# A change to a kernel

A Trainium2 kernel in raw Bass. Each change is traced through the code before it is run; then its result is given, and at the end why.

## The inputs

From the reference program:

~~~python
D_MODEL = 1024
BATCH = 1
SEQ = 1024
DEPTH = 1
DEC_BATCH = 8
DEC_SEQ = 4
PAST_LEN = 8192
PAGE_SIZE = 128
H_A = 4
DV_A = D_MODEL // H_A
DK_A = DV_A // 2
QK_A = H_A * DK_A
CONV_W = 4
H_B = 4
DV_B = D_MODEL // H_B
DK_B = DV_B // 2
QK_B = H_B * DK_B
GLA_RANK = 16
GLA_TAU = 16.0
CHUNK = 64
D_FF = ((8 * D_MODEL // 3 + 255) // 256) * 256
EPS = 1e-6
SPLIT_SIZES = (2 * QK_A, H_A * DV_A, H_A * DV_A, H_A, H_A,
               QK_B, QK_B, H_B * DV_B, H_B * DV_B, GLA_RANK,
               D_MODEL, D_MODEL)
N_IN = 2 * QK_A + 2 * H_A * DV_A + 2 * H_A + 2 * QK_B + 2 * H_B * DV_B + GLA_RANK + 2 * D_MODEL
kernel_name = "hybrid_mlstm_gla_adaln_step"
_drawn_inputs = setup_inputs
def setup_inputs(seed: int = 0) -> dict:
    key = jax.random.key(seed)
    ks = jax.random.split(key, 32)
    nrm = jax.random.normal
    D = D_MODEL
    inp = {}
    inp["x_prompt"] = nrm(ks[0], (BATCH, SEQ, D), jnp.float32)
    inp["x_sample"] = nrm(ks[1], (DEC_BATCH, DEC_SEQ, D), jnp.float32)
    inp["state_conv"] = nrm(ks[2], (DEPTH, DEC_BATCH, CONV_W - 1, 2 * QK_A), jnp.float32)
    inp["state_C"] = 0.1 * nrm(ks[3], (DEPTH, DEC_BATCH, H_A, DK_A, DV_A), jnp.float32)
    inp["state_n"] = nrm(ks[4], (DEPTH, DEC_BATCH, H_A, DK_A), jnp.float32)
    inp["state_m"] = 0.5 * nrm(ks[5], (DEPTH, DEC_BATCH, H_A), jnp.float32)
    inp["state_S"] = (DK_B ** -0.5) * nrm(ks[6], (DEPTH, DEC_BATCH, H_B, DK_B, DV_B), jnp.float32)
    inp["c_prompt"] = nrm(ks[7], (BATCH, D), jnp.float32)
    inp["c_sample"] = nrm(ks[8], (DEC_BATCH, D), jnp.float32)
    inp["g_norm1"] = 1.0 + 0.05 * nrm(ks[9], (DEPTH, D), jnp.float32)
    inp["g_norm2"] = 1.0 + 0.05 * nrm(ks[10], (DEPTH, D), jnp.float32)
    inp["w_ada"] = 0.5 * D ** -0.5 * nrm(ks[11], (DEPTH, D, 6 * D), jnp.float32)
    inp["b_ada"] = 0.02 * nrm(ks[12], (DEPTH, 6 * D), jnp.float32)
    inp["w_in"] = D ** -0.5 * nrm(ks[13], (DEPTH, D, N_IN), jnp.float32)
    inp["conv_w"] = 0.5 * nrm(ks[14], (DEPTH, CONV_W, 2 * QK_A), jnp.float32)
    inp["conv_b"] = 0.02 * nrm(ks[15], (DEPTH, 2 * QK_A), jnp.float32)
    inp["b_igate"] = 0.1 * nrm(ks[16], (DEPTH, H_A), jnp.float32)
    inp["b_fgate"] = jnp.linspace(3.0, 6.0, H_A, dtype=jnp.float32)[None, :] + 0.1 * nrm(ks[17], (DEPTH, H_A), jnp.float32)
    inp["g_head_a"] = 1.0 + 0.05 * nrm(ks[18], (DEPTH, H_A, DV_A), jnp.float32)
    inp["w_alpha"] = GLA_RANK ** -0.5 * nrm(ks[19], (DEPTH, GLA_RANK, QK_B), jnp.float32)
    inp["b_alpha"] = 2.0 + 0.1 * nrm(ks[20], (DEPTH, QK_B), jnp.float32)
    inp["g_head_b"] = 1.0 + 0.05 * nrm(ks[21], (DEPTH, H_B, DV_B), jnp.float32)
    inp["w_out"] = D ** -0.5 * nrm(ks[22], (DEPTH, D, D), jnp.float32)
    inp["w_ffn_gate"] = D ** -0.5 * nrm(ks[23], (DEPTH, D, D_FF), jnp.float32)
    inp["w_ffn_up"] = D ** -0.5 * nrm(ks[24], (DEPTH, D, D_FF), jnp.float32)
    inp["w_ffn_down"] = D_FF ** -0.5 * nrm(ks[25], (DEPTH, D_FF, D), jnp.float32)
    inp["g_final"] = 1.0 + 0.05 * nrm(ks[26], (D,), jnp.float32)
    return inp
def setup_inputs(seed=0):
    import zlib
    import numpy as np
    out = dict(_drawn_inputs(seed))
    spreads = {}
    factors = {'g_head_a': 7.318, 'g_head_b': 5.242, 'g_norm2': 3.851}
    for name, (base, spread) in spreads.items():
        noise = np.random.default_rng([zlib.crc32(name.encode()), seed]).standard_normal(out[name].shape)
        drawn = base * np.exp(spread * noise) if base else spread * noise
        out[name] = __import__('jax').numpy.asarray(drawn.astype(out[name].dtype))
    for name, factor in factors.items():
        out[name] = (out[name] * factor).astype(out[name].dtype)
    return out
~~~

## The kernel

This version passes the check below. Parts that the changes do not touch are left out, as marked.

~~~python
from contextlib import ExitStack
import concourse.bass as bass
from concourse import mybir
F32 = mybir.dt.float32
F32R = mybir.dt.float32r
BF16 = mybir.dt.bfloat16
U8 = mybir.dt.uint8
ALU = mybir.AluOpType
ACT = mybir.ActivationFunctionType
P = 128
D = 1024
KC = D // P
SEQ = 1024
NSEQ, SLEN = 8, 4
NS = NSEQ * SLEN
T = SEQ + NS
NC = SEQ // P
NT = NC + 1
H, DK, DV = 4, 128, 256
VX = DV + 1
W4 = 4
RANK = 16
FF = 2816
FT = FF // P
EPS = 1e-6
QSCALE = DK ** -0.5
TAU = 16.0
BIG = 1e30
NPC = 3
PC = T // NPC
NCOND = 1 + NSEQ
ZP = SEQ + W4 - 1
ZS = SLEN + W4 - 1
ZN = ZP + NSEQ * ZS
ZO = ZN - (W4 - 1)
KEEP = (W4 - 1) * NCOND
QK = H * DK
C_QA, C_KA = 0, QK
C_VA = 2 * QK
C_OA = C_VA + H * DV
C_IF = C_OA + H * DV
C_QB = C_IF + 2 * H
C_KB = C_QB + QK
C_VB = C_KB + QK
C_RB = C_VB + H * DV
C_LR = C_RB + H * DV
C_GA = C_LR + RANK
C_GB = C_GA + D
V_BADA = 0
V_G1 = V_BADA + 6 * KC
V_G2 = V_G1 + KC
V_CW = V_G2 + KC
V_CB = V_CW + W4 * KC
V_HA = V_CB + KC
V_HB = V_HA + KC
V_AL = V_HB + KC
NV = V_AL + H
LEVELS = [64, 32, 16, 8, 4, 2, 1]
NL = len(LEVELS) + 1
ROW_A, ROW_W, ROW_L = 0, 32, 64
def wait(e, sem, v):
    if not (isinstance(v, int) and v <= 0):
        e.wait_ge(sem, v)
class Steps:
    def __init__(self, engine, sem, per=0):
        self.e, self.sem, self.per, self.base, self.n, self.i = engine, sem, per, None, 0, 0
    def turn(self, i):
        if self.per:
            if self.base is None:
                self.base = self.n
            self.i, self.n = i, 0
    def value(self):
        return self.i * self.per + ((self.base or 0) + self.n)
    def did(self, ins):
        ins.then_inc(self.sem, 1)
        self.n += 1
        return self.n
    def link(self, ins):
        self.did(ins)
        self.e.wait_ge(self.sem, self.value())
def bc(ap, n):
    return ap.to_broadcast(list(ap.shape[:-1]) + [n])
def mid(ap, n):
    return ap.unsqueeze(1).to_broadcast([ap.shape[0], n, ap.shape[1]])
def setup_phase(nc, g, a):
    with ExitStack() as ctx:
        sb = lambda n, s, d=F32: ctx.enter_context(nc.sbuf_tensor(n, s, d))
        sem = lambda n: ctx.enter_context(nc.semaphore(n))
        NX = 4
        xs = sb("x_rows", [P, NX, D])
        X = sb("x_turned_rows", [P, KC, T])
# ... lines 92 to 95 left out
        NW, KH, NA = 3, 2, 4
# ... lines 97 to 104 left out
        NTMP = 4
# ... lines 106 to 118 left out
        SMALLB, ADAB = g.ps[4], g.ps[5]
        O_V, O_C, O_N, O_S = 0, P, P + KC * NCOND, P + KC * NCOND + NSEQ * H
        def turned(t, b):
            n = P if t < NC else NS
            return g.ps[(2 * t + b) % 4][:, :].rearrange("p (k t) -> p k t", t=P)[:, :, 0:n]
        JO = (0, 2, 1, 3)
        PARTS = [(0, 512), (512, 512), (SEQ, NS)]
        with nc.Block() as block:
            @block.sync
            def _(sp):
                def small(dst, src):
                    sp.dma_start(dst, src).then_inc(s_small, 16)
                small(vr[V_BADA:V_G1, :], a["b_ada"].rearrange("o (r c) -> (o r) c", c=P))
                small(vr[V_G1:V_G2, :], a["g_norm1"].rearrange("o (r c) -> (o r) c", c=P))
# ... lines 133 to 171 left out
                def keep(v, base, pattern, chan, fill=0.0, op=ge):
                    st.link(pool.affine_select(out=v, in_=v, compare_op=op, fill=fill, base=base,
                                               pattern=pattern, channel_multiplier=chan))
# ... lines 175 to 233 left out
                def ada_columns(j):
                    pe.wait_ge(s_arow, JO.index(j) + 1)
                    for n in range(4 * j, 4 * j + 4):
                        last = pe.transpose(ADAB[:, n * NCOND:(n + 1) * NCOND], ar[:, n * P:(n + 1) * P], g.ident[0:NCOND, 0:NCOND])
                    return last
# ... lines 239 to 299 left out
                def row(n):
                    dve.wait_ge(s_adau, KH * (n + 1))
                    dve.tensor_copy(ar[:, JO[n] * 512:(JO[n] + 1) * 512], g.ps[6 + n % 2][0:NCOND, :]).then_inc(s_arow, 1)
                def normed(k):
                    if k >= NTMP:
                        dve.wait_ge(s_lov if k % 2 else s_lo, (k - NTMP) // 2 + 1)
                    for b, (c0, m) in enumerate(PARTS):
                        ins = dve.tensor_tensor(tmp[:, k % NTMP, c0:c0 + m], X[:, k, c0:c0 + m], g.ps[b][:, 0:m], ALU.mult)
                    ins.then_inc(s_xn, 1)
                def affine(c):
                    dve.wait_ge(s_ada, c + 1)
                    four = slice(4 * c, 4 * c + 4)
                    for base in (0, KC):
                        n0 = base + 4 * c
                        st.did(dve.tensor_tensor(g.ada[:, n0:n0 + 4, :], ADAB[:, n0 * NCOND:(n0 + 4) * NCOND].rearrange("p (n c) -> p n c", c=NCOND),
                                                 bc(g.vec[:, n0:n0 + 4].unsqueeze(2), NCOND), ALU.add))
                    dve.wait_ge(s_dve, st.value())
                    st.link(dve.scalar_tensor_tensor(am[:, four, :], g.ada[:, KC + 4 * c:KC + 4 * c + 4, :], 1.0,
                                                     bc(g.vec[:, V_G1 + 4 * c:V_G1 + 4 * c + 4].unsqueeze(2), NCOND), ALU.add, ALU.mult))
                def lower(k):
                    dve.wait_ge(s_hi, k + 1)
                    dve.tensor_tensor(g.Hl[:, k, :], tmp[:, k % NTMP, :], g.Hh[:, k, :].bitcast(F32), ALU.subtract).then_inc(s_lov, 1)
                def shifted(k):
                    dve.wait_ge(s_xn, k + 1)
                    h = tmp[:, k % NTMP, :]
                    v = h[:, SEQ:T].rearrange("p (b r) -> p b r", r=SLEN)
                    st.did(dve.tensor_tensor(v, v, bc(am[:, k, 1:NCOND].unsqueeze(2), SLEN), ALU.mult))
                    st.did(dve.tensor_scalar(h[:, 0:SEQ], h[:, 0:SEQ], am[:, k, 0:1], g.ada[:, k, 0:1], ALU.mult, ALU.add))
                    dve.wait_ge(s_dve, st.value())
                    dve.tensor_tensor(v, v, bc(g.ada[:, k, 1:NCOND].unsqueeze(2), SLEN), ALU.add).then_inc(s_ht, 1)
# ... lines 330 to 354 left out
TILES = {"S": ["small", "q", "v0", "k", "v1"],
# ... lines 356 to 358 left out
NS_TILES, NW_TILES = len(TILES["S"]), len(TILES["A"])
COLUMN = {("A", "q"): (C_QB, DK), ("A", "k"): (C_KB, DK), ("A", "v"): (C_VB, DV), ("A", "o"): (C_OA, DV), ("A", "g"): (C_GA, DV),
          ("B", "q"): (C_QA, DK), ("B", "k"): (C_KA, DK), ("B", "v"): (C_VA, DV), ("B", "o"): (C_RB, DV), ("B", "g"): (C_GB, DV)}
CHAIN = [f"chunk{c}" for c in range(NC)]
SAMPLE = [f"sample{b}" for b in range(NSEQ)]
AT_SLOT = {
# ... lines 365 to 388 left out
USES = {"decay": 3, "scores": 3, "interq": 3, "keys": 3, "vt0": 3, "vt1": 3, "sample_out": 1, "turn0": 3, "turn1": 3,
        "alpha": 3, "rows_t": 3, **{s: 2 for s in CHAIN}, **{s: 1 for s in SAMPLE}, **{f"ada{q}": 1 for q in range(4)},
        **{f"level{l}": 1 + (l >= NL - 3) + (l == NL - 1) for l in range(NL)}}
def timeline(w):
    out, stages = [], sorted(AT_SLOT[w], key=lambda x: x[1])
    for s in range(6 * len(TILES[w])):
        out.append(("piece", s // 6, s // 3 % 2, s % 3))
        out += [(n,) for n, at in stages if at == s]
    assert len([x for x in out if len(x) == 1]) == len(stages)
    return out
TIMELINE = {w: timeline(w) for w in TILES}
USE = {w: {} for w in TILES}
NUSE = {}
# ... lines 402 to 408 left out
BEGUN = 1
NRB = 4
def uses_before(w, i, n):
    b = n % NRB
    mine = lambda w, m: sum(1 for x in range(m) if x % NRB == b)
    total, own = NUSE["S"], mine("S", NUSE["S"])
    if w == "S":
        return n, mine("S", n)
    total, own = total + i * (NUSE["A"] + NUSE["B"]), own + i * (mine("A", NUSE["A"]) + mine("B", NUSE["B"]))
    if w in "BL":
        total, own = total + NUSE["A"], own + mine("A", NUSE["A"])
    return total + n, own + mine(w, n)
def tile_index(w, i, l):
    return l if w == "S" else i * 2 * NW_TILES + (NS_TILES + l + (NW_TILES if w in "BL" else 0))
def after(w, i, l, h, by):
    l, h = l + (h + by) // 2, (h + by) % 2
    while l >= len(TILES[w]):
        l -= len(TILES[w])
        if w == "L":
            return None
        if w == "B":
            w, i = "A", i + 1
        else:
            w, i = ("A" if w == "S" else "L" if isinstance(i, int) and i == H - 1 else "B"), i
    return w, i, l, h
def static(i, per, k, n):
    assert per % n == 0
    return k % n, i * (per // n) + k // n
NEARLY = 5
RAW = 4
def w_half(w_in, w, i, l, h):
    name = TILES[w][l]
    base, step = COLUMN["B" if w in "SL" else w, name[0]]
    head = 0 if w == "S" else i + 1 if w == "B" and name[0] in "qkv" else i
    return w_in[:, 4 * h:4 * h + 4, bass.ds(head * step + (base + (P if name[1:] == "1" else 0)), P)]
def mixer_phase(nc, g, a, loops=True):
    with ExitStack() as ctx:
        sb = lambda n, s, d=F32: ctx.enter_context(nc.sbuf_tensor(n, s, d))
        sem = lambda n: ctx.enter_context(nc.semaphore(n))
        SPL = 2
# ... lines 449 to 451 left out
        Q = [g.early[:, 0, 0:T], sb("q_b", [P, T])]
        K = [g.early[:, 1, 0:T], sb("k_b", [P, T])]
        V = [sb("v_a", [P, NT, VX]), sb("v_b", [P, NT, VX])]
        VS, Z, CV = g.early[:, 2, 0:T], g.early[:, 3, :], g.early[:, 4, :]
        G = sb("gate", [P, 2, T])
        TG = sb("gate_t", [P, T])
        AT = sb("scores_t", [P, T])
        QD = sb("q_decayed", [P, T])
        KD = sb("k_decayed", [P, NT * P])
        TA = sb("temp_a", [P, T])
        TB = sb("temp_b", [P, T])
        ST = sb("sample_state", [P, NSEQ, VX])
        SS = sb("state", [P, 2, VX])
        M = sb("mix", [P, 2, T])
        HS = sb("sample_heads", [P, VX])
        QM = sb("q_masked", [P, NSEQ, NS])
# ... lines 468 to 508 left out
        def half(w, i, l, h):
            per = 4 * NW_TILES
            if w == "S":
                k, j = 2 * l + h, 0
            else:
                k, j = 2 * (NS_TILES + l + (NW_TILES if isB(w) else 0)) + h, i
            r, turns = static(j, per, k, RAW)
            s, _ = static(j, per, k, SPL)
            return r, s, turns, j * per + k
        def piece(w, i, l, c):
            per = 3 * 2 * NW_TILES
            if w == "S":
                k, j = 3 * l + c, 0
            else:
                k, j = 3 * (NS_TILES + l + (NW_TILES if isB(w) else 0)) + c, i
            return static(j, per, k, 4)
        def two(w, i, per=1, first=0):
            return i * (2 * per) + (first + (per if isB(w) else 0))
        def span(c):
            return c * PC, PC
        def wait_piece(e, w, i, l, c):
            if c < 2:
                t = tile_index(w, i, l)
                e.wait_ge(s_piece, t * 2 + (c + 1))
            else:
                e.wait_ge(s_used, half(w, i, l, 1)[3] + 1)
        def wait_evacuated(e, w, i, l):
            b, turns = piece(w, i, l, NPC - 1)
            e.wait_ge(s_pfree[b], turns + 1)
        def wait_use(e, w, i, n):
            e.wait_ge(s_full, uses_before(w, i, n)[0] + 1)
        def apart(e):
            e.nop(nofuse=True)
        def wait_read_use(e, w, i, n):
            e.wait_ge(s_free[n % NRB], uses_before(w, i, n)[1] + 1)
        def wait_read(e, w, i, stage):
            wait_read_use(e, w, i, USE[w][stage] + USES[stage] - 1)
        RB = lambda n: g.ps[4 + n % NRB]
        free = lambda n: s_free[n % NRB]
        PARTS = [(0, 512), (512, 512), (SEQ, NS)]
        def chunks(v):
            return v[:, 0:SEQ].rearrange("p (c t) -> p c t", t=P)
        HP = P // 2
        def halves(v, l, right):
            hs = LEVELS[l]
            return v.rearrange("p (n w) -> p n w", w=2 * hs)[:, :, hs * right:hs * (1 + right)]
        def seqs(v):
            return v[:, SEQ:T].rearrange("p (b t) -> p b t", t=SLEN)
        def run(engine, turn, body):
            body("S", 0)
            if loops:
                with engine.Fori(0, H - 1) as i:
                    body("A", i)
                    body("B", i)
            else:
                for i in range(H - 1):
                    body("A", i)
                    body("B", i)
            body("A", H - 1)
            body("L", H - 1)
        with nc.Block() as block:
            @block.sync
            def _(sp):
                def load_half(w, i, l, h):
                    r, _, turns, before = half(w, i, l, h)
                    sp.wait_ge(s_lo, before - (RAW - 1))
                    sp.dma_start(raw[:, r], w_half(w_in, w, i, l, h)).then_inc(s_w[r], 16)
                small = [(bif[:, 0:1], a["b_igate"].rearrange("o h -> h o")), (bif[:, 1:2], a["b_fgate"].rearrange("o h -> h o")),
                         (m0[:, :], a["state_m"][0].rearrange("b h -> h b")), (wal[64:64 + RANK, :], a["w_alpha"][0])]
                sp.nop().then_inc(s_sts, BEGUN)
                sp.nop().then_inc(s_mst, BEGUN)
                for dst, src in small:
                    sp.dma_start(dst, src, allow_slow_non_contiguous=True).then_inc(s_small, 16)
                def window(w, i):
                    for x in TIMELINE[w]:
# ... lines 584 to 588 left out
                        elif x[0].startswith("ada_load"):
                            q = int(x[0][-1])
                            n = two(w, i, 4) + q
                            wait_use(sp, w, i, USE[w][f"ada{q - 1}"] if q else 0)
                            sp.dma_start(wad[:, :, :], w_ada[:, :, bass.ds(n * P + 2 * D, P)]).then_inc(s_adl, 16)
                            if q == 0:
# ... lines 595 to 597 left out
                                src = a["state_S"] if isB(w) else a["state_C"]
                                sp.dma_start(ST[:, :, 0:DV], src[0, :, bass.ds(i, 1)].rearrange("b h d v -> d (h b) v")).then_inc(s_stl, 16)
                        elif x[0] == "level1" and w == "L":
                            wait_use(sp, w, i, USE[w]["level1"])
# ... lines 602 to 609 left out
                        elif x[0] == "rows_t":
                            sp.wait_ge(s_rows, 1)
                            sp.dma_start(a["m_p"][0].rearrange("o h -> h o"), me[:, 1, NC - 1:NC], allow_slow_non_contiguous=True).then_inc(s_small, 16)
                            sp.dma_start(a["m_s"][0].rearrange("b h -> h b"), me[:, 1, NC:2 * NC], allow_slow_non_contiguous=True).then_inc(s_small, 16)
                    if w == "L":
                        for j in range(2):
# ... lines 616 to 625 left out
            def _(pe):
                def mm_piece(w, i, l, h, c):
# ... lines 628 to 631 left out
                    if h == 0:
                        wait(pe, s_pfree[b], turns)
                    c0, n = span(c)
                    for m, (x, y) in enumerate(((Wh, g.Hh), (Wh, g.Hl), (Wl, g.Hh))):
# ... lines 636 to 648 left out
                    def use(n):
                        wait(pe, free(n), uses_before(w, i, n)[1])
                        return RB(n)
                    def full(ins):
                        ins.then_inc(s_full, 1)
                    def scores(n, kk, qq, samples=True):
                        for b in range(2):
                            bank = use(n + b)
                            for c in range(4 * b, 4 * b + 4):
                                last = pe.matmul(bank[:, (c % 4) * P:(c % 4 + 1) * P], kk[:, c * P:(c + 1) * P],
                                                 qq[:, c * P:(c + 1) * P], start=True, stop=True)
                            full(last)
                        if samples:
                            bank = use(n + 2)
                            apart(pe)
                            full(pe.matmul(bank[0:NS, 0:NS], kk[:, SEQ:T], qq[:, SEQ:T], start=True, stop=True))
                    def turned(n, src):
                        for b in range(2):
                            bank = use(n + b)
                            for c in range(4 * b, 4 * b + 4):
                                last = pe.transpose(bank[:, (c % 4) * P:(c % 4 + 1) * P], src[:, c * P:(c + 1) * P], g.ident[:, :])
                            full(last)
                        full(pe.transpose(use(n + 2)[0:NS, 0:P], src[:, SEQ:T], g.ident[:, :]))
# ... lines 672 to 779 left out
            def _(act):
                def split_hi(w, i, l, h):
                    r, s, turns, before = half(w, i, l, h)
                    act.wait_ge(s_w[r], turns * 16 + (16 + (32 if r < 2 else 0)))
                    wait(act, s_used, before - (SPL - 1))
                    act.activation(Wh[:, s], raw[:, r], ACT.Copy).then_inc(s_hi, 1)
                def evacuate(w, i, l, c):
                    name = TILES[w][l]
# ... lines 788 to 794 left out
                    conv = name in ("q", "k") and w in "SB"
                    if name == "small":
                        act.activation(M[0:H, 0, c0:c0 + n], src[0:H], ACT.Copy)
                        act.activation(M[0:H, 1, c0:c0 + n], src[32:32 + H], ACT.Copy)
                        last = act.activation(rows[64:64 + RANK, c0:c0 + n], src[64:64 + RANK], ACT.Copy)
                    elif conv:
                        if c == 0:
                            nth = (0 if w == "S" else i * 2 + 2) + (1 if name == "k" else 0)
                            wait(act, s_silu, nth)
                        last = act.activation(Z[:, W4 - 1 + c0:W4 - 1 + c0 + cut], src[:, 0:cut], ACT.Copy)
                        if last_c:
                            z = Z[:, ZP:ZN].rearrange("p (b t) -> p b t", t=ZS)[:, :, W4 - 1:ZS]
                            last = act.activation(z, src[:, cut:n].rearrange("p (b t) -> p b t", t=SLEN), ACT.Copy)
                    elif name in ("q", "k"):
                        last = act.activation((Q if name == "q" else K)[1][:, c0:c0 + n], src, ACT.Copy,
                                              scale=QSCALE if name == "q" else 1.0)
                    elif name[0] == "v":
                        last = act.activation(VS[:, c0:c0 + n], src, ACT.Copy)
                    elif name[0] == "o":
# ... lines 814 to 832 left out
                def window(w, i):
# ... lines 834 to 836 left out
                    for x in TIMELINE[w]:
# ... lines 838 to 863 left out
                        elif name in ("vt0", "vt1"):
                            j = int(name[2])
                            dst = V[0 if w in "SB" else 1]
                            for b in range(2):
                                wait_use(act, w, i, n + b)
                                act.activation(dst[:, 4 * b:4 * b + 4, j * P:(j + 1) * P],
                                               RB(n + b)[:, :].rearrange("p (c d) -> p c d", d=P), ACT.Copy).then_inc(free(n + b), 1)
                            wait_use(act, w, i, n + 2)
                            act.activation(dst[0:NS, NC, j * P:(j + 1) * P], RB(n + 2)[0:NS, 0:P], ACT.Copy).then_inc(free(n + 2), 1)
                        elif name == "decay":
                            act.wait_ge(s_warg, i + 1)
# ... lines 875 to 895 left out
                        elif name == "keys" and isB(w):
                            for b in range(2):
                                wait_use(act, w, i, n + b)
                                act.activation(KD[:, 512 * b:512 * b + 512], RB(n + b)[:, :], ACT.Copy).then_inc(free(n + b), 1)
                            wait_use(act, w, i, n + 2)
                            act.activation(KD[0:NS, SEQ:SEQ + P], RB(n + 2)[0:NS, 0:P], ACT.Copy).then_inc(free(n + 2), 1)
                        elif name in CHAIN or name == "sample_out":
                            c = CHAIN.index(name) if name in CHAIN else NC
# ... lines 904 to 906 left out
                            wait_use(act, w, i, u)
                            act.activation(dst, RB(u)[0:m, 0:vw], ACT.Copy).then_inc(s_hc, 1)
                            act.wait_ge(s_hc, two(w, i, NT) + (c + 1))
                            act.activation(RB(u)[0:m, 0:DV], RB(u)[0:m, 0:DV], ACT.Square,
# ... lines 911 to 914 left out
                def level_exp(act, w, i, l):
                    hs = LEVELS[l]
                    top = T if hs <= SLEN // 2 else SEQ
                    act.wait_ge(s_d, i * NL + (l + 1))
                    e = TB[:, 0:top].rearrange("p (n w) -> p n w", w=2 * hs)
                    act.activation(e[:, :, hs:2 * hs], e[:, :, hs:2 * hs], ACT.Exp, scale=1.0 / TAU)
                    act.activation(e[:, :, 0:hs], e[:, :, 0:hs], ACT.Exp, scale=-1.0 / TAU).then_inc(s_E, 1)
# ... lines 922 to 928 left out
                def split_lo(w, i, l, h):
                    _, s, _, before = half(w, i, l, h)
                    r = half(w, i, l, h)[0]
                    pool.wait_ge(s_hi, before + 1)
                    wait(pool, s_used, before - (SPL - 1))
                    pool.tensor_tensor(Wl[:, s], raw[:, r], Wh[:, s].bitcast(F32), ALU.subtract).then_inc(s_lo, 1)
# ... lines 935 to 974 left out
            def _(dve):
# ... lines 976 to 980 left out
                def conv(kt):
                    z = Z[:, ZP:ZN].rearrange("p (b t) -> p b t", t=ZS)
                    dve.memset(Z[:, 0:W4 - 1], 0.0)
                    dve.tensor_copy(z[:, :, 0:W4 - 1], g.sconvT[:, bass.ds(kt, 1), :].rearrange("p k (b j) -> p (k b) j", j=W4 - 1))
                    dve.tensor_copy(g.pk[:, bass.ds(kt, 1), 0:W4 - 1].rearrange("p k j -> p (k j)"), Z[:, SEQ:ZP])
                    link(dve.tensor_copy(g.pk[:, bass.ds(kt, 1), W4 - 1:KEEP].rearrange("p k (b j) -> p (k b) j", j=W4 - 1),
                                         z[:, :, SLEN:ZS]))
                    col = lambda v: g.vec[:, bass.ds(v + kt, 1)]
                    link(dve.tensor_scalar(CV[:, 0:ZO], Z[:, 0:ZO], col(V_CW), col(V_CB), ALU.mult, ALU.add))
                    did(dve.scalar_tensor_tensor(CV[:, 0:ZO], Z[:, 1:1 + ZO], col(V_CW + KC), CV[:, 0:ZO], ALU.mult, ALU.add))
                def taps(kt):
                    col = lambda v: g.vec[:, bass.ds(v + kt, 1)]
                    dve.wait_ge(s_dve, st.value())
                    link(dve.scalar_tensor_tensor(CV[:, 0:ZO], Z[:, 2:2 + ZO], col(V_CW + 2 * KC), CV[:, 0:ZO], ALU.mult, ALU.add))
                    dve.scalar_tensor_tensor(CV[:, 0:ZO], Z[:, 3:3 + ZO], col(V_CW + 3 * KC), CV[:, 0:ZO], ALU.mult, ALU.add).then_inc(s_cv, 1)
                def silu(m, dst, f):
                    dve.wait_ge(s_th, m)
                    link(dve.tensor_scalar(Z[:, 0:ZO], Z[:, 0:ZO], 1.0, 0.5 * f, ALU.add, ALU.mult))
                    dve.tensor_tensor(dst[:, 0:SEQ], Z[:, 0:SEQ], CV[:, 0:SEQ], ALU.mult)
                    tail = lambda v: v[:, ZP:ZN].rearrange("p (b t) -> p b t", t=ZS)[:, :, 0:SLEN]
                    dve.tensor_tensor(seqs(dst), tail(Z), tail(CV), ALU.mult).then_inc(s_silu, 1)
# ... lines 1002 to 1209 left out
                def level_diff(l, i):
                    hs = LEVELS[l]
                    top = T if hs <= SLEN // 2 else SEQ
                    b = TA[:, 0:top].rearrange("p (n w) -> p n w", w=2 * hs)
                    dve.tensor_tensor(TB[:, 0:top].rearrange("p (n w) -> p n w", w=2 * hs), b, bc(b[:, :, hs - 1:hs], 2 * hs),
                                      ALU.subtract).then_inc(s_d, 1)
                def rows_stage():
                    I, X, LF, B_, MM = M[0:H, 0, :], M[0:H, 1, :], AT[0:H, :], QD[0:H, :], TA[0:H, :]
# ... lines 1218 to 1249 left out
NBLK = FT // 2
def ffn_phase(nc, g, a, loops=True):
    with ExitStack() as ctx:
        sb = lambda n, s, d=F32: ctx.enter_context(nc.sbuf_tensor(n, s, d))
        sem = lambda n: ctx.enter_context(nc.semaphore(n))
        RING = 4
# ... lines 1256 to 1258 left out
        X = sb("x_t", [P, KC, T])
        NXR = 4
        OT = sb("y_rows", [P, NXR, D])
        SQ, SQT, TH, SG, AC = (g.early[:, m, 0:T] for m in range(NEARLY))
# ... lines 1263 to 1266 left out
        stm = sb("sample_temp", [P, NS])
# ... lines 1268 to 1270 left out
        GF = SQT
        def mixed(m):
            return g.early[:, m, 0:T] if m < NEARLY else Ah[:, (m - NEARLY) // 2, (m - NEARLY) % 2, :].bitcast(F32)
# ... lines 1274 to 1276 left out
        s_pf = [sem(f"f_bank_free{n}") for n in range(4)]
        s_ml, s_xl = [sem(f"mix_loaded{m}") for m in range(NEARLY, KC)], [sem(f"x_loaded{m}") for m in range(4)]
        s_mh, s_mlo, s_mlv = sem("mix_hi"), sem("mix_lo"), sem("mix_lo_by_vector")
        s_sq, s_sum, s_ms, s_rt, s_rd, s_rb = sem("squares_summed"), sem("norm2_sums"), sem("norm2_ms"), sem("norm2_sqrt"), sem("norm2_rows"), sem("norm2_bcast")
# ... lines 1281 to 1286 left out
        s_stm = sem("samples_gated")
# ... lines 1288 to 1293 left out
        LOOP = (NBLK - 1) // 2
        HALVES = {"out": 2, "proj": 8, "down": 4}
        PIECES = {"out": 3, "proj": 12, "down": 24}
        SIGNAL = {"out": 2, "proj": 8, "down": 22}
        class Place:
            def __init__(self, j, steps_before, in_turn):
                tot = lambda d, names: sum(d[x] for x in names)
                pre = ["out"] * KC + ["proj"]
                turn = ["proj", "down"] * 2
                n = lambda d: (tot(d, turn), tot(d, (pre if in_turn is not None else steps_before)) + tot(d, turn[:in_turn or 0]))
                self.j = j
                self.halves, self.pieces, self.fulls = n(HALVES), n(PIECES), n(SIGNAL)
            def half(self, k):
                per, base = self.halves
                s, turns = static(self.j, per, base + k, RING)
                return s, turns, self.j * per + (base + k)
            def piece(self, k):
                per, base = self.pieces
                return static(self.j, per, base + k, 4)
            def full(self, k):
                per, base = self.fulls
                return self.j * per + (base + k)
        def out_place(n):
            return Place(0, ["out"] * n, None)
        def run(engine, step):
            for n in range(KC):
                step("out", n, 0, out_place(n))
            step("norm2", 0, 0, None)
            step("proj", 0, 0, Place(0, ["out"] * KC, None))
            def turn(j):
                step("proj", j * 2 + 1, 1, Place(j, None, 0))
                step("down", j * 2, 0, Place(j, None, 1))
                step("proj", j * 2 + 2, 0, Place(j, None, 2))
                step("down", j * 2 + 1, 1, Place(j, None, 3))
            if loops:
                with engine.Fori(0, LOOP) as j:
                    turn(j)
            else:
                for j in range(LOOP):
                    turn(j)
            step("down", NBLK - 1, 0, Place(LOOP, None, 0))
        def source(kind, b, k):
            if kind == "out":
                return w_out[:, 4 * k:4 * k + 4, bass.ds(b * P, P)]
            if kind == "proj":
                t, h = k // 2, k % 2
                src = w_gate if t % 2 == 0 else w_up
                return src[:, 4 * h:4 * h + 4, bass.ds(b * (2 * P) + (t // 2) * P, P)]
            n0, f = k // 2, k % 2
            rows = w_down[bass.ds(b * (2 * P) + f * P, P), 512 * n0:512 * n0 + 512]
            return rows.rearrange("p (n c) -> p n c", c=P)
        def span(c):
            return c * PC, PC
        def ahead(split, pl, t):
            for k in (2 * t, 2 * t + 1):
                split(pl, k)
        def is_last(b):
            return isinstance(b, int) and b == NBLK - 1
        def wait_full(e, kind, pl, k):
            if kind == "down":
                nh, r = k // 12, k % 12
                if r == 11:
                    e.wait_ge(s_used, pl.half(2 * nh + 1)[2] + 1)
                else:
                    e.wait_ge(s_piece, pl.full(11 * nh + r) + 1)
            else:
                t, c = k // 3, k % 3
                if c == 2:
                    e.wait_ge(s_used, pl.half(2 * t + 1)[2] + 1)
                else:
                    e.wait_ge(s_piece, pl.full(2 * t + c) + 1)
        MISC = g.ps[4:8]
        ENDB = g.ps[4:8] + g.ps[0:4]
        NE = len(ENDB) // 2
        PARTS = [(0, 512), (512, 512), (SEQ, NS)]
        seqv = lambda v: v.rearrange("p (b t) -> p b t", t=SLEN)
        with nc.Block() as block:
            @block.sync
            def _(sp):
# ... lines 1373 to 1380 left out
                def step(kind, b, par, pl):
                    if kind == "norm2":
                        return
                    if kind == "out" and b == 1:
                        sp.wait_ge(s_cc, 2)
                        sp.dma_start(a["conv_p"].rearrange("o b j c -> (o b j) c"), co[0:W4 - 1, :]).then_inc(s_out, 16)
                        sp.dma_start(a["conv_s"].rearrange("o b j c -> (o b j) c"), co[W4 - 1:KEEP, :]).then_inc(s_out, 16)
                        sp.dma_start(a["n_p"].rearrange("o b h d -> (o b h) d"), stn[0:H, :]).then_inc(s_out, 16)
                        sp.dma_start(a["n_s"].rearrange("o b h d -> (o b h) d"), stn[H:H * NCOND, :]).then_inc(s_out, 16)
# ... lines 1390 to 1409 left out
            def _(pe):
                def tile3(pl, t, mix=False, first=False):
                    for h in range(2):
# ... lines 1413 to 1418 left out
                        for c in range(NPC):
                            bnk, turns = pl.piece(3 * t + c)
                            if h == 0:
                                wait(pe, s_pf[bnk], turns)
                            c0, n = span(c)
                            for m, (x, y) in enumerate(((Wh, g.Hh), (Wh, g.Hl), (Wl, g.Hh))):
# ... lines 1425 to 1439 left out
                def step(kind, b, par, pl):
# ... lines 1441 to 1445 left out
                    elif kind == "down":
                        pe.wait_ge(s_al, b * 6 + 6)
                        for nh in range(2):
# ... lines 1449 to 1453 left out
                            for r in range(12):
                                n, c = r // 3, r % 3
                                bnk, turns = pl.piece(12 * nh + r)
                                wait(pe, s_pf[bnk], turns)
                                c0, w = span(c)
                                for f in range(2):
# ... lines 1460 to 1466 left out
                    elif kind == "norm2":
# ... lines 1468 to 1470 left out
                        for b, (c0, m) in enumerate(PARTS):
                            pe.matmul(MISC[b][0:1, 0:m], g.ones[:, 0:1], SQ[:, c0:c0 + m], start=True, stop=False)
                            pe.matmul(MISC[b][0:1, 0:m], g.ones[:, 0:1], SG[:, c0:c0 + m], start=False, stop=True).then_inc(s_row, 1)
                        pe.wait_ge(s_rowc, len(PARTS))
                        for t in range(NT):
# ... lines 1476 to 1479 left out
                        for b, (c0, m) in enumerate(PARTS):
                            n = P if b < 2 else NS
                            pe.matmul(MISC[b][:, 0:m], g.ones[0:n, :], SQ[0:n, c0:c0 + m], start=True, stop=True).then_inc(s_rb, 1)
                for half_ in range(2):
                    for k in range(4):
                        kk = 4 * half_ + k
                        last = pe.transpose(MISC[half_][0:KEEP, k * P:(k + 1) * P], g.pk[:, kk, :], g.ident[:, :])
                pe.transpose(MISC[2][0:H * NCOND, 0:P], g.nout[:, :], g.ident[:, :]).then_inc(s_co, 1)
                run(pe, step)
                lastp = Place(LOOP, None, 0)
                bnk, turns = lastp.piece(23)
                pe.wait_ge(s_pf[bnk], turns + 1)
                for t in range(NT):
                    n = P if t < NC else NS
                    for b in range(2):
                        if t >= NE and b == 0:
                            pe.wait_ge(s_fo, t - NE + 1)
                        for k in range(4):
                            last = pe.transpose(ENDB[2 * (t % NE) + b][0:n, k * P:(k + 1) * P], X[:, 4 * b + k, t * P:t * P + n], g.ident[:, :])
                        last.then_inc(s_ft, 1)
            @block.scalar
            def _(act):
                def hi(pl, k):
                    s, turns, before = pl.half(k)
                    act.wait_ge(s_w[s], turns * 16 + 16)
                    wait(act, s_used, before - (RING - 1))
                    act.activation(Wh[:, s], raw[:, s], ACT.Copy).then_inc(s_hi, 1)
                def step(kind, b, par, pl):
                    if kind == "out":
                        ahead(hi, pl, 1)
                    elif kind == "norm2":
                        for b, (c0, m) in enumerate(PARTS):
                            act.wait_ge(s_row, b + 1)
                            act.activation(TH[0:1, c0:c0 + m], MISC[b][0:1, 0:m], ACT.Copy).then_inc(s_rowc, 1)
                        act.wait_ge(s_ms, 1)
                        act.activation(small[:, 1, :], small[:, 0, :], ACT.Sqrt).then_inc(s_rt, 1)
                        for k in range(KC):
                            act.wait_ge(s_h, k + 1)
                            act.activation(g.Hh[:, k, :], (SQT, TH, SG)[k % 3][:, :], ACT.Copy).then_inc(s_hh, 1)
                    elif kind == "proj":
                        for t in range(4):
# ... lines 1521 to 1529 left out
                def gate(b, f, pl):
                    for c in range(NPC):
                        wait_full(act, "proj", pl, 6 * f + c)
                        bnk, _ = pl.piece(6 * f + c)
                        c0, w = span(c)
                        act.activation(TH[:, c0:c0 + w], g.ps[bnk][:, 0:w], ACT.Tanh, scale=0.5).then_inc(s_th, 1)
                def up(b, f, par, pl):
                    for c in range(NPC):
                        bnk, turns = pl.piece(6 * f + 3 + c)
                        act.wait_ge(s_pf[bnk], turns + 1)
                        c0, w = span(c)
                        act.activation(Ah[:, par, f, c0:c0 + w], AC[:, c0:c0 + w], ACT.Copy).then_inc(s_ah, 1)
                for m in range(KC):
                    if m == 2:
# ... lines 1544 to 1546 left out
                    if m >= NEARLY:
                        act.wait_ge(s_ml[m - NEARLY], 16)
                    act.activation(g.Hh[:, m, :], mixed(m), ACT.Copy).then_inc(s_mh, 1)
                run(act, step)
                for t in range(NT + 1):
# ... lines 1552 to 1561 left out
                        act.activation(fss[:, t - 1, 2:3], fss[:, t - 1, 2:3], ACT.Sqrt).then_inc(s_fr, 1)
            @block.gpsimd
            def _(pool):
                def lo(pl, k):
                    s, _, before = pl.half(k)
                    pool.wait_ge(s_hi, before + 1)
                    wait(pool, s_used, before - (RING - 1))
                    pool.tensor_tensor(Wl[:, s], raw[:, s], Wh[:, s].bitcast(F32), ALU.subtract).then_inc(s_lo, 1)
                def squares(n):
                    bnk, turns = out_place(n).piece(2)
                    pool.wait_ge(s_pf[bnk], turns + 1)
                    if n == 0:
                        pool.tensor_tensor(SQ[:, :], X[:, 0, :], X[:, 0, :], ALU.mult).then_inc(s_sq, 1)
                    else:
                        pool.wait_ge(s_sq, n)
                        st.link(pool.tensor_tensor(SQT[:, :], X[:, n, :], X[:, n, :], ALU.mult))
                        pool.tensor_tensor(SQ[:, :], SQ[:, :], SQT[:, :], ALU.add).then_inc(s_sq, 1)
                def step(kind, b, par, pl):
                    if kind == "out":
                        ahead(lo, pl, 1)
# ... lines 1582 to 1609 left out
            def _(dve):
                st = Steps(dve, s_dve)
                link, did = st.link, st.did
                def step(kind, b, par, pl):
                    if kind == "out":
                        if b % 2 == 0:
                            dve.wait_ge(s_xl[b // 2], 16)
                        for c in range(NPC):
                            if c == NPC - 1:
                                samples("out", pl, c, b, 2 * KC, b + 1)
                            add_prompt("out", pl, c, b, c, 2 * KC)
                    elif kind == "norm2":
                        dve.wait_ge(s_stm, 2 * KC)
                        bnk, turns = out_place(KC - 1).piece(NPC - 1)
                        dve.wait_ge(s_pf[bnk], turns + 1)
                        dve.tensor_tensor(SG[:, :], X[:, KC - 1, :], X[:, KC - 1, :], ALU.mult).then_inc(s_sql, 1)
                        dve.wait_ge(s_sum, 1)
                        sums = MISC[3][:, 64:64 + 2 * NT].rearrange("p (t o) -> p t o", o=2)
                        dve.tensor_scalar(small[:, 0, 0:NC], sums[:, 0:NC, 0], 1.0 / D, EPS, ALU.mult, ALU.add)
                        dve.tensor_scalar(small[0:NS, 0, NC:NT], sums[0:NS, NC:NT, 0], 1.0 / D, EPS, ALU.mult, ALU.add).then_inc(s_ms, 1)
# ... lines 1630 to 1637 left out
                        for k in range(KC):
# ... lines 1639 to 1647 left out
                            dve.tensor_scalar(t[:, 0:SEQ], t[:, 0:SEQ], g.ada[:, 3 * KC + k, 0:1], None, ALU.add)
                            dve.tensor_tensor(v, v, bc(g.ada[:, 3 * KC + k, 1:NCOND].unsqueeze(2), SLEN), ALU.add).then_inc(s_h, 1)
                    elif kind == "proj":
                        for f in range(2):
                            n = b * 6 + 3 * f
                            for c in range(NPC):
# ... lines 1654 to 1656 left out
                                dve.scalar_tensor_tensor(SG[:, c0:c0 + w], TH[:, c0:c0 + w], 1.0, g.ps[bnk][:, 0:w],
                                                         ALU.add, ALU.mult).then_inc(s_pf[bnk], 1)
                            for c in range(NPC):
                                c0, w = span(c)
                                bnk, _ = pl.piece(6 * f + 3 + c)
                                gb, gt = pl.piece(6 * f + c)
                                wait_full(dve, "proj", pl, 6 * f + 3 + c)
                                dve.wait_ge(s_pf[gb], gt + 1)
                                wait(dve, s_al, n - 3 + (c + 1))
                                dve.scalar_tensor_tensor(AC[:, c0:c0 + w], SG[:, c0:c0 + w], 0.5, g.ps[bnk][:, 0:w],
                                                         ALU.mult, ALU.mult).then_inc(s_pf[bnk], 1)
                    else:
                        for k in range(24):
                            n, c = 4 * (k // 12) + k % 12 // 3, k % 3
                            if c == NPC - 1:
                                samples("down", pl, k, n, 5 * KC, b * KC + (KC + n + 1))
                            add_prompt("down", pl, k, n, c, 5 * KC)
                def add_prompt(kind, pl, k, n, c, vec):
                    wait_full(dve, kind, pl, k)
                    bnk, _ = pl.piece(k)
                    c0, w = span(c)
                    m = min(w, SEQ - c0)
                    dve.scalar_tensor_tensor(X[:, n, c0:c0 + m], g.ps[bnk][:, 0:m], g.ada[:, vec + n, 0:1], X[:, n, c0:c0 + m],
                                             ALU.mult, ALU.add).then_inc(s_pf[bnk], 1)
                def samples(kind, pl, k, n, vec, count):
                    wait_full(dve, kind, pl, k)
                    bnk, _ = pl.piece(k)
                    wait(dve, s_stm, count * 2 - 2)
                    dve.tensor_tensor(seqv(stm[:, :]), seqv(g.ps[bnk][:, PC - NS:PC]), bc(g.ada[:, vec + n, 1:NCOND].unsqueeze(2), SLEN),
                                      ALU.mult).then_inc(s_stm, 1)
                    dve.wait_ge(s_stm, count * 2 - 1)
                    dve.tensor_tensor(X[:, n, SEQ:T], X[:, n, SEQ:T], stm[:, :], ALU.add).then_inc(s_stm, 1)
                def rows_out(t):
                    n = P if t < NC else NS
                    dve.wait_ge(s_fr, t + 1)
                    link(dve.reciprocal(fss[:, t, 3:4], fss[:, t, 2:3]))
                    if t == 0:
                        dve.wait_ge(s_out, 16 * 4)
                    if t >= NXR:
                        dve.wait_ge(s_y[t % NXR], 16 * (t // NXR))
                    for b in range(2):
                        ins = dve.scalar_tensor_tensor(OT[0:n, t % NXR, 512 * b:512 * b + 512], ENDB[2 * (t % NE) + b][0:n, :], fss[0:n, t, 3:4],
                                                       GF[0:n, 512 * b:512 * b + 512], ALU.mult, ALU.mult)
                    ins.then_inc(s_fo, 1)
# ... lines 1701 to 1723 left out
def build(nc, a, outs, loops=True):
# ... lines 1725 to 1727 left out
    g.x_d = nc.dram_tensor("x_scratch", (P, KC, T), F32, kind="Internal").ap()
    g.mix_d = nc.dram_tensor("mix_scratch", (P, KC, T), F32, kind="Internal").ap()
    with ExitStack() as ctx:
        sb = lambda n, s, d=F32: ctx.enter_context(nc.sbuf_tensor(n, s, d))
        g.ps = [ctx.enter_context(nc.psum_tensor(f"bank{n}", [P, 512], F32)) for n in range(8)]
# ... lines 1733 to 1742 left out
        g.vec = sb("vectors", [P, P])
        g.cT = sb("c_t", [P, KC, NCOND])
        g.ada = sb("ada", [P, 6 * KC, NCOND])
# ... lines 1746 to 1750 left out
        g.s_early = ctx.enter_context(nc.semaphore("mix_loaded_early"))
        g.raw = sb("w_raw", [P, RAW, 4, P])
        g.s_w = [ctx.enter_context(nc.semaphore(f"w_loaded{n}")) for n in range(RAW)]
# ... lines 1754 to 1756 left out
DVE_PER = 34
LOOPS = True
_INS = ["x_prompt", "x_sample", "state_conv", "state_C", "state_n", "state_m", "state_S", "c_prompt", "c_sample",
        "g_norm1", "g_norm2", "w_ada", "b_ada", "w_in", "conv_w", "conv_b", "b_igate", "b_fgate", "g_head_a",
        "w_alpha", "b_alpha", "g_head_b", "w_out", "w_ffn_gate", "w_ffn_up", "w_ffn_down", "g_final"]
_OUTS = [("y_prompt", (1, SEQ, D)), ("y_sample", (NSEQ, SLEN, D)),
# ... lines 1763 to 1766 left out
def kernel(**inputs):
# ... lines 1768 to 1772 left out
    for name in _INS:
        x = _np.ascontiguousarray(inputs[name])
        arrays[f"in_{name}"] = x
        args[name] = nc.dram_tensor(f"in_{name}", x.shape, F32, kind="ExternalInput").ap()
    for name, shape in _OUTS:
        outs[name] = nc.dram_tensor(f"out_{name}", shape, F32, kind="ExternalOutput").ap()
# ... lines 1779 to 1782 left out
~~~

## The check

Each version is built for the chip and then run in the instruction-level simulator with its race detector on. The run must end, and the outputs must be finite and agree with the reference within bounds. A version can fail by a data race, a semaphore race, a deadlock, NaN or inf, wrong values, a read of memory that it has not written, or a refusal by the build. The simulator fills memory that was never written with NaN and refuses most reads of bytes that still belong to an earlier tile.

## Change 1, to the kernel above

~~~diff
--- before.py
+++ after.py
@@ -27,7 +27,6 @@
 TAU = 16.0
 BIG = 1e30
 NPC = 3
-PC = T // NPC
 NCOND = 1 + NSEQ
 ZP = SEQ + W4 - 1
 ZS = SLEN + W4 - 1
@@ -525,7 +524,7 @@
         def two(w, i, per=1, first=0):
             return i * (2 * per) + (first + (per if isB(w) else 0))
         def span(c):
-            return c * PC, PC
+            return c * P * 4, (P * 4, P * 4, NS)[c]
         def wait_piece(e, w, i, l, c):
             if c < 2:
                 t = tile_index(w, i, l)
@@ -801,7 +800,8 @@
                         if c == 0:
                             nth = (0 if w == "S" else i * 2 + 2) + (1 if name == "k" else 0)
                             wait(act, s_silu, nth)
-                        last = act.activation(Z[:, W4 - 1 + c0:W4 - 1 + c0 + cut], src[:, 0:cut], ACT.Copy)
+                        if cut:
+                            last = act.activation(Z[:, W4 - 1 + c0:W4 - 1 + c0 + cut], src[:, 0:cut], ACT.Copy)
                         if last_c:
                             z = Z[:, ZP:ZN].rearrange("p (b t) -> p b t", t=ZS)[:, :, W4 - 1:ZS]
                             last = act.activation(z, src[:, cut:n].rearrange("p (b t) -> p b t", t=SLEN), ACT.Copy)
@@ -1343,7 +1343,7 @@
             rows = w_down[bass.ds(b * (2 * P) + f * P, P), 512 * n0:512 * n0 + 512]
             return rows.rearrange("p (n c) -> p n c", c=P)
         def span(c):
-            return c * PC, PC
+            return c * P * 4, (P * 4, P * 4, NS)[c]
         def ahead(split, pl, t):
             for k in (2 * t, 2 * t + 1):
                 split(pl, k)
@@ -1486,9 +1486,7 @@
                         last = pe.transpose(MISC[half_][0:KEEP, k * P:(k + 1) * P], g.pk[:, kk, :], g.ident[:, :])
                 pe.transpose(MISC[2][0:H * NCOND, 0:P], g.nout[:, :], g.ident[:, :]).then_inc(s_co, 1)
                 run(pe, step)
-                lastp = Place(LOOP, None, 0)
-                bnk, turns = lastp.piece(23)
-                pe.wait_ge(s_pf[bnk], turns + 1)
+                pe.wait_ge(s_stm, 2 * KC * (1 + NBLK))
                 for t in range(NT):
                     n = P if t < NC else NS
                     for b in range(2):
@@ -1568,8 +1566,7 @@
                     wait(pool, s_used, before - (RING - 1))
                     pool.tensor_tensor(Wl[:, s], raw[:, s], Wh[:, s].bitcast(F32), ALU.subtract).then_inc(s_lo, 1)
                 def squares(n):
-                    bnk, turns = out_place(n).piece(2)
-                    pool.wait_ge(s_pf[bnk], turns + 1)
+                    pool.wait_ge(s_stm, 2 * (n + 1))
                     if n == 0:
                         pool.tensor_tensor(SQ[:, :], X[:, 0, :], X[:, 0, :], ALU.mult).then_inc(s_sq, 1)
                     else:
@@ -1617,7 +1614,8 @@
                         for c in range(NPC):
                             if c == NPC - 1:
                                 samples("out", pl, c, b, 2 * KC, b + 1)
-                            add_prompt("out", pl, c, b, c, 2 * KC)
+                            else:
+                                add_prompt("out", pl, c, b, c, 2 * KC)
                     elif kind == "norm2":
                         dve.wait_ge(s_stm, 2 * KC)
                         bnk, turns = out_place(KC - 1).piece(NPC - 1)
@@ -1670,21 +1668,22 @@
                             n, c = 4 * (k // 12) + k % 12 // 3, k % 3
                             if c == NPC - 1:
                                 samples("down", pl, k, n, 5 * KC, b * KC + (KC + n + 1))
-                            add_prompt("down", pl, k, n, c, 5 * KC)
+                            else:
+                                add_prompt("down", pl, k, n, c, 5 * KC)
                 def add_prompt(kind, pl, k, n, c, vec):
                     wait_full(dve, kind, pl, k)
                     bnk, _ = pl.piece(k)
                     c0, w = span(c)
-                    m = min(w, SEQ - c0)
-                    dve.scalar_tensor_tensor(X[:, n, c0:c0 + m], g.ps[bnk][:, 0:m], g.ada[:, vec + n, 0:1], X[:, n, c0:c0 + m],
+                    dve.scalar_tensor_tensor(X[:, n, c0:c0 + w], g.ps[bnk][:, 0:w], g.ada[:, vec + n, 0:1], X[:, n, c0:c0 + w],
                                              ALU.mult, ALU.add).then_inc(s_pf[bnk], 1)
                 def samples(kind, pl, k, n, vec, count):
                     wait_full(dve, kind, pl, k)
                     bnk, _ = pl.piece(k)
                     wait(dve, s_stm, count * 2 - 2)
-                    dve.tensor_tensor(seqv(stm[:, :]), seqv(g.ps[bnk][:, PC - NS:PC]), bc(g.ada[:, vec + n, 1:NCOND].unsqueeze(2), SLEN),
+                    dve.tensor_tensor(seqv(stm[:, :]), seqv(g.ps[bnk][:, 0:NS]), bc(g.ada[:, vec + n, 1:NCOND].unsqueeze(2), SLEN),
                                       ALU.mult).then_inc(s_stm, 1)
                     dve.wait_ge(s_stm, count * 2 - 1)
+                    dve.nop(nofuse=True).then_inc(s_pf[bnk], 1)
                     dve.tensor_tensor(X[:, n, SEQ:T], X[:, n, SEQ:T], stm[:, :], ALU.add).then_inc(s_stm, 1)
                 def rows_out(t):
                     n = P if t < NC else NS
~~~

### Trace

1. Hunks in order.
   - `PC` (352) is deleted.
   - The mixer `span(c)` becomes (0,512), (512,512), (1024,32). It touches piece banks `g.ps[0..3]`.
   - `evacuate` guards the prompt copy into `Z` with `if cut:`.
   - The ffn `span` gets the same split, touching `TH`, `SG`, `AC`, `Ah`, `X` and banks 0..3.
   - The PE tail swaps the `s_pf` wait for `s_stm >= 2*KC*(1+NBLK)`.
   - `squares(n)` waits on `s_stm >= 2*(n+1)`.
   - `out` and `down` call `add_prompt` only for c = 0, 1.
   - `add_prompt` uses `w` instead of `m`.
   - `samples` reads bank columns 0:32 and adds a DVE `nop` that increments `s_pf[bnk]`.

2. Is T covered, and does each piece fit? 512+512+32 = 1056 = T. 512 fp32 values are 2048 bytes, exactly one bank, and the Trainium skill's PSUM page sets that as the limit for one matmul output. Banks are declared `[P, 512]`, so `[:, 0:512]` is in bounds. No piece crosses SEQ any more. Printed users of columns above 351 in piece banks: the setup phase and the ffn tail. The mixer's stage banks are `g.ps[4 + n % NRB]` and ffn's `MISC` is 4..7, neither overlapping 0..3. No collision appears in the printed lines.

3. Does any printed line still name `PC`? Both `span` functions, `samples` and the definition were the printed users; all are changed. The bodies of `mm_piece`, `tile3` and part of `evacuate` are left out, and nothing is assumed about them.

4. `evacuate` for conv tiles. The lines defining `cut` and `last_c` are left out. From their use, `src[:, cut:n]` is rearranged with t=4 into eight sequences, so for the last piece n - cut must be 32. With n = 32 that gives cut = 0, and for c = 0, 1 `cut` has to be 512 for the copy into `Z`. Writes are Z[3:515], Z[515:1027], then the 8x4 sample places. Those first two cover 3..1026, and ZP = 1027, so the prompt is complete. For c = 2 the guard avoids a zero-length operand, and `last` is set by the sample copy because `last_c` holds. The WAR wait on `s_silu` sits at c = 0, which still runs first. No unset `last` and no gap.

5. Other mixer tiles: `small`, `q`, `k` and `v` write `c0:c0+n` from an n-wide `src`, so the shape is consistent at n = 32. Signals: `wait_piece` uses `s_piece` for c < 2 and `s_used` for c = 2, by piece number, not width. NPC stays 3, so `piece()` gives the same bank and turn values. Counts hold.

6. `s_pf` counts in ffn. Previously `add_prompt` gave one increment per piece and `samples` none. Now c = 0, 1 get one from `add_prompt`, and c = 2 gets one from the `nop`. First trip, out 0: pieces 0, 1, 2 on banks 0, 1, 2, one increment each. Out 7: piece 23 is on bank 3 with turns 5; bank 3 has served pieces 3, 7, 11, 15, 19, 23, six increments, and the norm2 DVE wait asks turns+1 = 6. Down: k = 2, 5, ..., 23 go through `samples`, the other 16 through `add_prompt`, 24 in all, matching `PIECES["down"]`. No lost or doubled increment.

7. Is the `nop` increment an early release? The PSUM page warns that an increment on a trailing nop is not a completion signal. Here the order is `tensor_tensor(... ps[bnk][:, 0:NS] ...).then_inc(s_stm, 1)`, `dve.wait_ge(s_stm, count * 2 - 1)`, then the nop. The wait can be met only once that `tensor_tensor` completes: DVE is the printed incrementer, and the value before it was forced to 2*count-2. The bank is read only by that instruction, so at the nop nothing still reads it. The later add reads `stm`, not the bank. The warning does not bite.

8. Can the nop's increment overtake an earlier engine increment of the same `s_pf[bnk]`? The earlier one belongs to the piece four before. PE waits `s_pf[bnk] >= turns` before it writes the bank again, and `wait_full` on DVE follows that PE write. The older increment has therefore landed. In a `proj` to `down` transition the same `wait(pe, s_pf[bnk], turns)` is printed in the down loop. No semaphore race.

9. Does the add still see finished `stm`? The wait precedes the nop, and the add is issued after both on one sequencer, so its read follows the `tensor_tensor`'s completion. The next `samples` overwrites `stm` only after `s_stm >= 2*count-2`, which includes this add. RAW and WAR both close. The nop is sequencer-only and has no operand to check.

10. Same-engine read-modify-write of X. Samples of tile n in block b+1 come eight counts later behind the `s_stm` wait. Each half of the prompt part, such as X[:, n, 0:512], was written by an `add_prompt` that increments its bank's `s_pf`; PE waited for that before reusing the bank many pieces ago, and DVE waits on later PE pieces. The reordered release of c = 2 pieces carries only sample columns, which have `s_stm`. Ordered.

11. `squares(n)` reads X[:, n, 0:1056] after `s_stm >= 2*(n+1)`. After out tile n the value is 2(n+1): 2 for n=0, 8 for n=3, 14 for n=6. That last increment is the sample add's. Do the two prompt writes also precede it? They are earlier on DVE, whose queue the skill calls strict FIFO, and it also describes the next op as starting once the pipe empties. That page excepts ops which are not held, but between the c = 1 write and the final add stands a wait for the intervening `tensor_tensor` to complete. So two later engine instructions, one awaited, follow the prompt write before the increment fires. Waiting for the old `s_pf` alone would now miss the sample add, since the nop fires before it; this wait covers it.

12. norm2 on DVE squares X[:, 7, :] after `s_stm >= 16` and `s_pf` of piece 23. The 16th increment is the tile 7 sample add, so the weaker `s_pf` meaning is harmless.

13. The PE tail. NBLK = 22 // 2 = 11, so the wait is 16*12 = 192. The last down block b = 10, n = 7 has count 80+8+7+1 = 96 and ends at 192. Reachable exactly, and not earlier. It implies the last write of X samples, and the bank 0..3 reads sit before it in DVE order. Transposes into `ENDB` banks 0..3 start at t = 2, after the wait. The loop middle, for example b = 5, n = 0: count 49, waits 96 then 97, leaves 98; block 4 ended at 2*48 = 96. Continuous, no deadlock.

14. `proj` pieces: TH, SG, AC and Ah are cut with the same `span` by ACT and DVE, and `s_th`, `s_al` and `s_pf` count pieces. PE's down step waits `s_al >= b*6+6`, which covers all pieces. Width does not enter. `samples` reads bank columns 0:32, which is where a 32-wide piece starting at 1024 lands; the old 320:352 would have been unwritten.

15. Forecast: no fault is found. The riskiest new access is the reuse of a c = 2 bank by PE after the nop's release, closed by `dve.wait_ge(s_stm, count * 2 - 1)`; second is the `squares` read, closed by its `s_stm` wait. What remains is left-out code that might name `PC` or depend on the 352 width. The version should pass.

Verdict before the run: it passes the check (chance of passing: 88 in 100).

### Result

The version passed the check. It also gave the right result on a Trainium2 chip.

## Why change 1 passed

A near version failed with a data race:

~~~text
RaceCondition: Single-core race (core 0)
READ(x_t) without proper synchronization with prior op WRITE(x_t) which is DVE instruction #786, but this READ is only synchronized with DVE instructions through #785.
Prior Instruction I-11370 : DVE TensorTensor out=[dt.float32@x_t_set+1024:[[8448, 128], [1, 32]]] in=[dt.float32@x_t_set+1024:[[8448, 128], [1, 32]], dt.float32@sample_temp_set:[[32, 128], [1, 32]]] op=AluOpType.add  update:S[samples_gated]++1
[cut]
~~~

From that version to this one:

~~~diff
--- before.py
+++ after.py
@@ -28,5 +28,4 @@
 BIG = 1e30
 NPC = 3
-PC = T // NPC
 NCOND = 1 + NSEQ
 ZP = SEQ + W4 - 1
@@ -1488,7 +1487,5 @@
                 pe.transpose(MISC[2][0:H * NCOND, 0:P], g.nout[:, :], g.ident[:, :]).then_inc(s_co, 1)
                 run(pe, step)
-                lastp = Place(LOOP, None, 0)
-                bnk, turns = lastp.piece(23)
-                pe.wait_ge(s_pf[bnk], turns + 1)
+                pe.wait_ge(s_stm, 2 * KC * (1 + NBLK))
                 for t in range(NT):
                     n = P if t < NC else NS
@@ -1570,6 +1567,5 @@
                     pool.tensor_tensor(Wl[:, s], raw[:, s], Wh[:, s].bitcast(F32), ALU.subtract).then_inc(s_lo, 1)
                 def squares(n):
-                    bnk, turns = out_place(n).piece(2)
-                    pool.wait_ge(s_pf[bnk], turns + 1)
+                    pool.wait_ge(s_stm, 2 * (n + 1))
                     if n == 0:
                         pool.tensor_tensor(SQ[:, :], X[:, 0, :], X[:, 0, :], ALU.mult).then_inc(s_sq, 1)
~~~

The place easiest to break is the consumer of `X` after the sample columns are added. `samples` now issues `dve.nop(nofuse=True).then_inc(s_pf[bnk], 1)` before the add into `X[:, n, SEQ:T]`, and no `add_prompt` follows for c = 2. So a c = 2 count in `s_pf` proves that the bank was read, but not that the add after the nop is done. The add itself reports to `s_stm`.

In the near version `squares(n)` still waited on `s_pf[bnk]` of piece 2. The message names the unordered write: the add at `x_t_set+1024`, width 32, with `samples_gated`, so the sample columns of tile 0, with the reader covered only through #785. The reader is cut; likely it is `squares(0)` on Pool. The old tail wait on piece 23 would by itself leave only the add of tile 7 open, which lies at another offset.

`pool.wait_ge(s_stm, 2 * (n + 1))` waits for the add's own increment, 2 for tile 0. `pe.wait_ge(s_stm, 2 * KC * (1 + NBLK))` is 192, the last add. In the original kernel the c = 2 `add_prompt` came after the sample add and carried the `s_pf` increment. The deciding rule, that a reader needs a wait covering the write itself, comes from the message and the code.

The trace in hindsight. The forecast was right. Step 11 decided it: the nop fires before the sample add, and the new `s_stm` wait covers it; step 13 does the same for the tail, 16 * 12 = 192. One detail is false: step 14 says the old 320:352 "would have been unwritten". Only a 32-wide piece leaves them alone; the piece banks also take 512-wide pieces, as bank 2 does with piece 6, and banks 0 to 3 already served the earlier phases, so a read there would return stale data. Steps 3 and 4 rested on left-out lines for `PC`, `cut` and `last_c`; the pass settles that nothing run there needs the old width. The chip result was right too.

To carry over. When a bank-free increment is moved ahead of a later write to another buffer, check every reader that used that semaphore as proof of the later write, and wait on the increment the write itself carries.
